# A change to a kernel

A Trainium2 kernel in Tile. Each change is traced through the code before it is run; then its result is given, and at the end why.

## The inputs

From the reference program:

~~~python
D_MODEL = 2048
BATCH = 1
SEQ = 256
DEPTH = 1
CHUNK = 64
Q_BLOCK = 128
EPS = 1e-6
ROPE_THETA = 10000.0
RET_HEADS = 8
RET_QK_DIM = 128
RET_V_DIM = 256
RET_QK_W = RET_HEADS * RET_QK_DIM
RET_V_W = RET_HEADS * RET_V_DIM
MLA_HEADS = 16
Q_LORA = 512
KV_LORA = 512
QK_NOPE = 128
QK_ROPE = 64
V_HEAD = 128
MLA_QK_DIM = QK_NOPE + QK_ROPE
MLA_V_W = MLA_HEADS * V_HEAD
D_FF = 4 * D_MODEL
IN_SPLITS = (RET_QK_W, RET_QK_W, RET_V_W, RET_V_W, Q_LORA, KV_LORA, QK_ROPE, D_MODEL, D_MODEL)
N_IN = sum(IN_SPLITS)
kernel_name = "hybrid_retention_mla_gated_encoder"
_drawn_inputs = setup_inputs
def setup_inputs(seed: int = 0) -> dict:
    key = jax.random.key(seed)
    ks = jax.random.split(key, 20)
    f32 = jnp.float32
    def nrm(k, shape, fan_in):
        return jax.random.normal(k, shape, f32) * (fan_in ** -0.5)
    def gain(k, shape):
        return 1.0 + 0.02 * jax.random.normal(k, shape, f32)
    x = jax.random.normal(ks[0], (BATCH, SEQ, D_MODEL), f32)
    start = jax.random.randint(ks[1], (BATCH, 1), 0, 4096, dtype=jnp.int32)
    positions = (start + jnp.arange(SEQ, dtype=jnp.int32)[None, :]).astype(jnp.int32)
    return {
        "x": x,
        "positions": positions,
        "norm_mix_g": gain(ks[2], (DEPTH, D_MODEL)),
        "w_in": nrm(ks[3], (DEPTH, D_MODEL, N_IN), D_MODEL),
        "ret_norm_g": gain(ks[4], (DEPTH, RET_V_W)),
        "w_ret_o": nrm(ks[5], (DEPTH, RET_V_W, D_MODEL), RET_V_W),
        "q_a_norm_g": gain(ks[6], (DEPTH, Q_LORA)),
        "w_q_b": nrm(ks[7], (DEPTH, Q_LORA, MLA_HEADS * MLA_QK_DIM), Q_LORA),
        "kv_a_norm_g": gain(ks[8], (DEPTH, KV_LORA)),
        "w_kv_b": nrm(ks[9], (DEPTH, KV_LORA, MLA_HEADS * (QK_NOPE + V_HEAD)), KV_LORA),
        "w_mla_o": nrm(ks[10], (DEPTH, MLA_V_W, D_MODEL), MLA_V_W),
        "w_out": nrm(ks[11], (DEPTH, D_MODEL, D_MODEL), D_MODEL),
        "norm_mlp_g": gain(ks[12], (DEPTH, D_MODEL)),
        "w_up": nrm(ks[13], (DEPTH, D_MODEL, D_FF), D_MODEL),
        "w_down": nrm(ks[14], (DEPTH, D_FF, D_MODEL), D_FF),
        "norm_f_g": gain(ks[15], (D_MODEL,)),
    }
def setup_inputs(seed=0):
    import zlib
    import numpy as np
    out = dict(_drawn_inputs(seed))
    spreads = {}
    factors = {'norm_mix_g': 3.887,
     'ret_norm_g': 22.912,
     'q_a_norm_g': 24.533,
     'kv_a_norm_g': 26.908,
     'norm_mlp_g': 12.366,
     'norm_f_g': 20.905}
    for name, (base, spread) in spreads.items():
        noise = np.random.default_rng([zlib.crc32(name.encode()), seed]).standard_normal(out[name].shape)
        drawn = base * np.exp(spread * noise) if base else spread * noise
        out[name] = __import__('jax').numpy.asarray(drawn.astype(out[name].dtype))
    for name, factor in factors.items():
        out[name] = (out[name] * factor).astype(out[name].dtype)
    return out
~~~

## The kernel

This version passes the check below. Parts that the changes do not touch are left out, as marked.

~~~python
import math
from contextlib import ExitStack
import numpy as np
import concourse.bass as bass
import concourse.bacc as bacc
import concourse.tile as tile
from concourse import mybir
from concourse._compat import with_exitstack
from concourse.bass_utils import run_bass_kernel_spmd
F32 = mybir.dt.float32
F32R = mybir.dt.float32r
BF16 = mybir.dt.bfloat16
I32 = mybir.dt.int32
AF = mybir.ActivationFunctionType
ALU = mybir.AluOpType
P = 128
S = 256
D = 2048
KT = D // P
LORA = 512
LT = LORA // P
RH = 8
MH = 16
CHUNK = 64
DFF = 8192
FT = DFF // P
SU = 4
SJ = KT // 2
ST = SU * 1024 // P
EARLY, LATE = 3, 2
SSF = 68
EPS = 1e-6
QK_SCALE = float(192.0 ** -0.5)
LOWEST = -3.4e38
WARM = 8
MASKED = -3.0e38
MAGIC = 12582912.0
INV_2PI = float(np.float32(1.0 / (2.0 * math.pi)))
C1 = 6.25
C2 = 17.0 / 512.0
C3 = float(np.float32(2.0 * math.pi - C1 - C2))
PI_F = 3.1415925
V_MIX, V_RET, V_QA, V_KV, V_MLP, V_INV = 0, 16, 32, 36, 40, 56
N_VEC = 60
LEAD = S + 3 * P
LEAD_TILES = (0, 6, 11)
LEAD_CHUNKS = (0, 1, 2, 4, 6, 8, 11, 14, 16)
C_ID, C_MASK = 0, 128
N_CONST = 512
def _consts():
    c = np.zeros((P, N_CONST), np.float32)
    c[:, C_ID : C_ID + P] = np.eye(P)
    p = np.arange(P)
    own = np.where(p[None, :] // CHUNK <= p[:, None] // CHUNK, 0.0, MASKED)
    c[:, C_MASK : C_MASK + 128] = own
    c[:, C_MASK + 256 : C_MASK + 384] = own
    return c
def _rope_cols():
    c = np.zeros((P, 4), np.float32)
    p = np.arange(P)
    inv64 = (10000.0 ** (-np.arange(64, dtype=np.float64) / 64)).astype(np.float32)
    inv32 = (10000.0 ** (-np.arange(32, dtype=np.float64) / 32)).astype(np.float32)
    c[:, 0] = np.tile(inv64, 2)
    c[:, 1] = np.tile(inv32, 4)
    c[:, 2] = np.where(p < 64, 1.0, -1.0)
    c[:, 3] = np.where(p % 64 < 32, 1.0, -1.0)
    return c
def _decay():
    lg = np.log(1.0 - 2.0 ** (-5.0 - np.arange(RH)))[None, :, None, None]
    m = np.arange(P)[:, None, None, None]
    n = np.arange(P)[None, None, None, :]
    diag = np.where(
        n // CHUNK < m // CHUNK, 0.0, np.exp(lg * np.abs(n - m))
    )
    diag = np.where(n // CHUNK > m // CHUNK, np.exp(lg * (n - m)), diag)
    off = np.exp(lg * (n + P - m))
    d = np.concatenate([diag, off], axis=2) * 128.0 ** -0.5
    return np.ascontiguousarray(d.reshape(P, RH, 256).astype(np.float32))
@with_exitstack
def block_kernel(ctx: ExitStack, tc: tile.TileContext, A):
    nc = tc.nc
    V, SC, G, PE = nc.vector, nc.scalar, nc.gpsimd, nc.tensor
    act = ctx.enter_context(tc.tile_pool(name="act", bufs=6))
    wp = ctx.enter_context(tc.tile_pool(name="wp", bufs=3))
    cp = ctx.enter_context(tc.tile_pool(name="cp", bufs=1))
    sm = ctx.enter_context(tc.tile_pool(name="sm", bufs=2))
    pmm = ctx.enter_context(tc.tile_pool(name="pmm", bufs=4, space=bass.MemoryType.PSUM))
    pat = ctx.enter_context(tc.tile_pool(name="pat", bufs=4, space=bass.MemoryType.PSUM))
    def big(name, dt=F32, shape=(P, KT, S)):
        return act.tile(list(shape), dt, tag="act16", name=name)
    class Pair:
        def __init__(self, name):
            self.t = [big(f"{name}{i}", F32R, (P, KT // 2, 2, S)) for i in range(2)]
        def both(self, k):
            return self.t[k // 8][:, k % 8].rearrange("p j n -> p (j n)")
        def hi(self, k, sl=slice(None)):
            return self.t[k // 8][:, k % 8, 0, sl]
        def lo(self, k, sl=slice(None)):
            return self.t[k // 8][:, k % 8, 1, sl]
        def span(self, k, n):
            b = self.t[k // 8][:, k % 8 : k % 8 + n]
            return b[:, :, 0], b[:, :, 1]
    class Lora:
        def __init__(self, t):
            self.t = t
        def both(self, k):
            return self.t[:, k].rearrange("p j n -> p (j n)")
        def hi(self, k, sl=slice(None)):
            return self.t[:, k, 0, sl]
        def lo(self, k, sl=slice(None)):
            return self.t[:, k, 1, sl]
    def mmps(name):
        return pmm.tile([P, 512], F32, tag="mm", name=name)
    def atps(name):
        return pat.tile([P, 512], F32, tag="at", name=name)
    uid = [0]
    def wtile(kind, shape):
        uid[0] += 1
        dt, bufs = (F32, 5) if kind == "raw" else (F32R, 4)
        return wp.tile(shape, dt, tag=kind, bufs=bufs, name=f"{kind}{uid[0]}")
    def weights(src, shape):
        raw, hi, lo = (wtile(kind, shape) for kind in ("raw", "hi", "lo"))
        load = nc.sync.dma_start(raw, src)
        if uid[0] < 40:
            tc.keep_in_program_order(load)
        SC.copy(hi, raw)
        V.tensor_tensor(out=lo, in0=raw, in1=hi.bitcast(F32), op=ALU.subtract)
        return hi, lo
    HK = KT // 2
    def t_pass1(out, w, x, k0, n, start):
        for k in range(n):
            PE.matmul(out, w[0][:, k], x.both(k0 + k), start=start and k == 0, stop=False)
    def t_pass2(out, w, x, k0, n, stop):
        for k in range(n):
            PE.matmul(out[:, :S], w[1][:, k], x.hi(k0 + k), start=False, stop=stop and k == n - 1)
    def t_half(out, src, x, half):
        w = weights(src[:, half * HK : (half + 1) * HK], [P, HK, P])
        t_pass1(out, w, x, half * HK, HK, half == 0)
        t_pass2(out, w, x, half * HK, HK, half == 1)
    def t_unit(out, src, x):
        ws = [weights(src[:, half * HK : (half + 1) * HK], [P, HK, P]) for half in range(2)]
        for half, w in enumerate(ws):
            t_pass1(out, w, x, half * HK, HK, half == 0)
        for half, w in enumerate(ws):
            t_pass2(out, w, x, half * HK, HK, half == 1)
    def lora_pair(src, x):
        hi, lo = weights(src, [P, 2, LT, P])
        ps = mmps(f"lt{uid[0]}")
        for i in range(2):
            out = ps[:, i * S : (i + 1) * S]
            for k in range(LT):
                PE.matmul(out, hi[:, i, k], x.hi(k), start=k == 0, stop=False)
                PE.matmul(out, hi[:, i, k], x.lo(k), start=False, stop=False)
            for k in range(LT):
                PE.matmul(out, lo[:, i, k], x.hi(k), start=False, stop=k == LT - 1)
            yield i, out
    def n_unit(outs, src, x, k0, nk, start, stop):
        for kh in range(0, nk, 2):
            w = weights(src[:, kh : kh + 2], [P, 2, 512])
            first, last = start and kh == 0, stop and kh == nk - 2
            for t, out in enumerate(outs):
                n_tile(out, w, x, t, k0 + kh, 2, first, last)
    def n_tile(out, w, x, t, k0, nk, start, stop):
        ts = slice(t * P, (t + 1) * P)
        for k in range(nk):
            PE.matmul(out, x.hi(k0 + k, ts), w[0][:, k], start=start and k == 0, stop=False)
            PE.matmul(out, x.lo(k0 + k, ts), w[0][:, k], start=False, stop=False)
        for k in range(nk):
            PE.matmul(out, x.hi(k0 + k, ts), w[1][:, k], start=False, stop=stop and k == nk - 1)
    PRODUCTS = ((3, 0, 0), (4, 0, 1), (2, 1, 0), (5, 1, 1), (6, 2, 0), (1, 2, 1), (7, 3, 0))
    class Combos:
        FORM = {2: 0, 5: 1, 6: 2, 4: 3}
        RAW = {1: (1, 0), 3: (0, 1), 7: (1, 1)}
        def __init__(self, name, pair):
            self.name, self.pair, self.t = name, pair, []
        def make(self, c):
            if c % 2 == 0:
                self.t.append(big(f"{self.name}{c // 2}", F32R, (P, KT // 4, 2, 4, P)))
            x, q = wtile("raw", [P, 2, 2, 2, P]), wtile("raw", [P, 2, 4, P])
            hi, lo = self.pair.span(4 * c, 4)
            xs = x.rearrange("p j k t n -> p (j k) (t n)")
            V.tensor_tensor(out=xs, in0=hi.bitcast(F32), in1=lo.bitcast(F32), op=ALU.add)
            a11, a12, a21, a22 = (x[:, :, k, t] for t in range(2) for k in range(2))
            a2, a5, a6, a4 = (q[:, :, f] for f in range(4))
            V.tensor_tensor(out=a2, in0=a11, in1=a12, op=ALU.subtract)
            V.tensor_tensor(out=a5, in0=a11, in1=a21, op=ALU.subtract)
            V.tensor_tensor(out=a6, in0=a2, in1=a21, op=ALU.subtract)
            V.tensor_tensor(out=a4, in0=a6, in1=a22, op=ALU.add)
            o = self.t[-1][:, c % 2 * 2 : c % 2 * 2 + 2]
            split(o[:, :, 0], o[:, :, 1], q)
        def get(self, f, j):
            if f in self.RAW:
                k, t = self.RAW[f]
                ts = slice(t * P, (t + 1) * P)
                return self.pair.hi(2 * j + k, ts), self.pair.lo(2 * j + k, ts)
            o = self.t[j // 4][:, j % 4]
            return o[:, 0, self.FORM[f]], o[:, 1, self.FORM[f]]
    def s_step(qs, src, x, j, between):
        rb = wtile("raw", [P, 2, 512])
        ra = zp.tile([P, 2, 512], F32, tag="sraw", bufs=2, name=f"sraw{uid[0]}")
        nc.sync.dma_start(ra, src[:, :2])
        nc.sync.dma_start(rb, src[:, 2:])
        fa, fb = (forms[:, 2 * (j % 2) + i] for i in range(2))
        G.tensor_tensor(out=fa, in0=rb[:, 1:].to_broadcast([P, 2, 512]), in1=ra, op=ALU.add)
        V.tensor_tensor(out=fb[:, 0], in0=fa[:, 0], in1=ra[:, 1], op=ALU.add)
        V.tensor_tensor(out=fb[:, 1], in0=fb[:, 0], in1=rb[:, 0], op=ALU.add)
        ws = []
        for i, r in enumerate((ra, fa, fb, rb[:, :1])):
            if i:
                hi, lo = (
                    zp.tile([P, r.shape[1], 512], F32R, tag=kind, bufs=5, name=f"{kind}{uid[0]}{i}")
                    for kind in ("shi", "slo")
                )
            else:
                hi, lo = (wtile(kind, [P, 2, 512]) for kind in ("hi", "lo"))
            split(hi, lo, r)
            ws.append((hi, lo))
        for n, (f, i, o) in enumerate(PRODUCTS):
            if n == 4:
                between()
            (ah, al), (hi, lo) = x.get(f, j), ws[i]
            first, last = j == 0, j == SJ - 1
            PE.matmul(qs[f], ah, hi[:, o], start=first, stop=False)
            PE.matmul(qs[f], al, hi[:, o], start=False, stop=False)
            PE.matmul(qs[f], ah, lo[:, o], start=False, stop=last)
    def s_end(qs, out, tmp):
        t3, e, f = (tmp[:, i] for i in range(3))
        c11, c12, c21, c22 = (out[:, t, c] for t in range(2) for c in range(2))
        def tt(o, a, b, op=ALU.add):
            V.tensor_tensor(out=o, in0=a, in1=b, op=op)
        SC.copy(t3, qs[3])
        tt(e, qs[6], t3)
        tt(f, qs[2], e, ALU.subtract)
        tt(c21, qs[4], f)
        tt(c11, qs[5], f)
        tt(e, e, qs[5], ALU.subtract)
        tt(c12, qs[1], e)
        tt(c22, qs[7], t3)
    def join(out, ps):
        t = sm.tile([P, S], F32, tag="join", bufs=2, name="join")
        SC.copy(t, ps[:, S:])
        V.tensor_tensor(out=out, in0=ps[:, :S], in1=t, op=ALU.add)
    def joined(ps):
        t = sm.tile([P, S], F32, tag="val", bufs=2, name="val")
        join(t, ps)
        return t
    def split(hi, lo, val, scale=None):
        if scale is None:
            SC.copy(hi, val)
            V.tensor_tensor(out=lo, in0=val, in1=hi.bitcast(F32), op=ALU.subtract)
        else:
            SC.activation(hi, val, AF.Copy, scale=scale)
            V.scalar_tensor_tensor(
                lo, in0=val, scalar=scale, in1=hi.bitcast(F32), op0=ALU.mult, op1=ALU.subtract
            )
    ones = cp.tile([P, P], F32, name="ones")
    G.memset(ones, 1.0)
    negh = cp.tile([P, 2], F32, name="negh")
    G.memset(negh, -0.5)
    halfpi = cp.tile([P, 1], F32, name="halfpi")
    G.memset(halfpi, math.pi / 2.0)
    warm = cp.tile([P, 1], F32, name="warm")
    SC.activation(warm, halfpi, AF.Copy)
    rctx = ExitStack()
    rope_pool = rctx.enter_context(tc.tile_pool(name="rope", bufs=2))
    cold = rope_pool.tile([P, 512], BF16, tag="cold", bufs=1, name="cold")
    V.memset(cold, 0.0)
    spin = atps("spin")
    for _ in range(WARM):
        PE.matmul(spin, cold[:, :P], cold, start=True, stop=True)
    ictx = ExitStack()
    ip = ictx.enter_context(tc.tile_pool(name="ip", bufs=1))
    def mm3(out, st, mv, start=True, stop=True):
        (sh, sl), (mh, ml) = st, mv
        PE.matmul(out, sh, mh, start=start, stop=False)
        PE.matmul(out, sh, ml, start=False, stop=False)
        PE.matmul(out, sl, mh, start=False, stop=stop)
    lead = [act.tile([P, 4096], F32, tag="act16", name=f"lead{i}") for i in range(3)]
    vec0 = lead[0][:, :N_VEC]
    x = Pair("x")
    posi = ip.tile([P, S], I32, name="posi")
    firsts = [mmps(f"first{j}") for j in range(3)]
    def lead_at(k):
        i = sum(k >= b for b in LEAD_TILES[1:])
        return lead[i], (N_VEC if i == 0 else 0) + (k - LEAD_TILES[i]) * LEAD
    def lead_x(k):
        t, o = lead_at(k)
        return t[:, o : o + S]
    wt = {}
    for k0, k1 in zip(LEAD_CHUNKS, LEAD_CHUNKS[1:]):
        n = k1 - k0
        hs = slice(k0 % HK, k0 % HK + n)
        if k0 % HK == 0:
            wt = [[wtile(kind, [P, HK, P]) for kind in ("hi", "lo")] for j in range(3)]
        t, o = lead_at(k0)
        d = N_VEC + k0 * LEAD
        skip = N_VEC if k0 == 0 else 0
        tc.keep_in_program_order(
            nc.sync.dma_start(t[:, o - skip : o + n * LEAD], A["lead"][:, d - skip : d + n * LEAD])
        )
        if k0 == 1:
            nc.sync.dma_start(posi, A["positions"].partition_broadcast(P))
        blk = t[:, o : o + n * LEAD].rearrange("p (k c) -> p k c", c=LEAD)
        for k in range(k0, k1):
            split(x.hi(k), x.lo(k), lead_x(k), scale=vec0[:, V_MIX + k : V_MIX + k + 1])
        for j, (hi, lo) in enumerate(wt):
            split(hi[:, hs], lo[:, hs], blk[:, :, S + j * P : S + (j + 1) * P])
        for ps, (hi, lo) in zip(firsts, wt):
            w = hi[:, hs], lo[:, hs]
            t_pass1(ps, w, x, k0, n, k0 == 0)
            t_pass2(ps, w, x, k0, n, k1 == KT)
    vec = cp.tile([P, N_VEC], F32, name="vec")
    tc.keep_in_program_order(G.tensor_copy(vec, vec0))
    posf = ip.tile([P, S], F32, name="posf")
    tc.keep_in_program_order(G.tensor_copy(posf, posi))
    angs = []
    def angles(j):
        ang = ip.tile([P, S], F32, name=f"ang{j}")
        G.tensor_scalar(ang, posf, vec[:, V_INV + j : V_INV + j + 1], None, op0=ALU.mult)
        kk = ip.tile([P, S], F32, name=f"kk{j}")
        step = ip.tile([P, S], F32, tag="step", name=f"step{j}")
        for _ in range(2):
            G.tensor_scalar(kk, ang, INV_2PI, MAGIC, op0=ALU.mult, op1=ALU.add)
            G.tensor_scalar(kk, kk, MAGIC, None, op0=ALU.subtract)
            for cc in (C1, C2, C3):
                G.tensor_scalar(step, kk, cc, None, op0=ALU.mult)
                G.tensor_tensor(out=ang, in0=ang, in1=step, op=ALU.subtract)
        V.tensor_scalar(ang, ang, PI_F, -PI_F, op0=ALU.min, op1=ALU.max)
        V.scalar_tensor_tensor(kk, in0=ang, scalar=-1.0, in1=ang, op0=ALU.mult, op1=ALU.max)
        angs.append((ang, kk))
    angles(0)
    early = ip.tile([P, 6, S], F32, name="early")
    for j in range(3):
        join(early[:, j], firsts[j])
    con = cp.tile([P, N_CONST], F32, name="con")
    tc.keep_in_program_order(nc.sync.dma_start(con, A["con"]))
    ident = con[:, C_ID : C_ID + P]
    mask = con[:, C_MASK : C_MASK + 384]
    def rms(out, ss, n, width):
        V.tensor_scalar(out, ss, 1.0 / n, EPS, op0=ALU.mult, op1=ALU.add)
        G.tensor_tensor(out=out, in0=out, in1=negh[:, :width], op=ALU.pow)
# ... lines 342 to 345 left out
    xn = ip.tile([P, 2, D], F32, name="xn")
    ssx = ip.tile([P, 2], F32, name="ssx")
    def load_x(t):
        tc.keep_in_program_order(nc.sync.dma_start(xn[:, t], A["x"][t * P : (t + 1) * P]))
        SC.activation(xn[:, t], xn[:, t], AF.Square, accum_out=ssx[:, t : t + 1])
# ... lines 351 to 358 left out
    rx = cp.tile([P, 2], F32, name="rx")
    rms(rx, ssx, D, 2)
    rr = ip.tile([P, 2, P], F32, name="rr")
# ... lines 362 to 366 left out
    rxb = rope_pool.tile([P, S], F32, tag="rxb", bufs=1, name="rxb")
    V.tensor_copy(rxb, pb[:, :S])
    tabs = []
    def table(j):
        ang, kk = angs[j]
        sgn = vec[:, V_INV + 2 + j : V_INV + 3 + j]
        cos, sin = (
            (ip if j == 0 else rope_pool).tile([P, S], F32, tag=f"{name}{j}", bufs=1, name=f"{name}{j}")
            for name in ("cos", "sin")
        )
        tc.keep_in_program_order(SC.activation(sin, ang, AF.Sin, scale=sgn))
        tc.keep_in_program_order(SC.activation(cos, kk, AF.Sin, scale=-1.0, bias=halfpi))
# ... lines 379 to 385 left out
    def rope(out, ps, cos, sin, step):
        tmp = rope_pool.tile([P, S], F32, tag="rope", name="rope")
        for d in range(0, P, step):
            s = d + step if (d // step) % 2 == 0 else d - step
            V.tensor_tensor(
                out=tmp[d : d + step], in0=ps[s : s + step], in1=sin[s : s + step], op=ALU.mult
            )
        V.tensor_tensor(out=out, in0=ps, in1=cos, op=ALU.mult)
        V.tensor_tensor(out=out, in0=out, in1=tmp, op=ALU.add)
    qk = big("qk", shape=(P, 2, RH, S))
    for u in range(6, 2 * RH):
        ps = mmps(f"qk{u}")
# ... lines 398 to 410 left out
    def gate(out, ps):
        join(out, ps)
        V.tensor_tensor(out=out, in0=out, in1=rxb, op=ALU.mult)
        SC.activation(out, out, AF.Sigmoid)
    def gate_unit(i):
        pg = mmps(f"gr{i}")
        t_unit(pg, A["w_gret"][i], x)
        gate(m1[:, i], pg)
    with tc.tile_pool(name="rp", bufs=1) as rp:
        dec = rp.tile([P, RH, 256], F32, name="dec")
        nc.sync.dma_start(dec, A["dec"])
        preps, sgs, sds, ons = {}, {}, {}, {}
        def ret_gate(u):
            h, j = divmod(u, 2)
            if j == 0:
                sgs[h] = rp.tile([P, 2, S], F32, tag="sg", bufs=2, name=f"sg{h}")
            pg = mmps(f"rg{u}")
            t_unit(pg, A["w_rg"][u], x)
            o = sgs[h][:, j]
            join(o, pg)
            V.tensor_tensor(out=o, in0=o, in1=rxb, op=ALU.mult)
            SC.activation(o, o, AF.Silu)
        def ret_prep(h):
            q, k = qk[:, 0, h], qk[:, 1, h]
            qs = rp.tile([P, 2, S], F32R, tag="qs", bufs=2, name=f"qs{h}")
            ks = rp.tile([P, 2, P], F32R, tag="ks", bufs=2, name=f"ks{h}")
            vs = rp.tile([P, 2, 2, S], F32R, tag="vs", bufs=2, name=f"vs{h}")
            split(ks[:, 0], ks[:, 1], k[:, :P])
            split(qs[:, 0], qs[:, 1], q)
            split(vs[:, 0], vs[:, 1], rv[:, :, h * S : (h + 1) * S])
            preps[h] = qs, ks, vs
        def ret_scores(h):
            q, k = qk[:, 0, h], qk[:, 1, h]
            qs, ks, _ = preps[h]
            pS = atps(f"rs{h}")
            mm3(pS[:, :S], (ks[:, 0], ks[:, 1]), (qs[:, 0], qs[:, 1]))
            PE.matmul(pS[:, S:384], k[:, P:], q[:, P:], start=True, stop=True)
            sd = rp.tile([P, 384], F32, tag="sd", bufs=2, name=f"sd{h}")
            V.tensor_tensor(out=sd[:, :S], in0=pS[:, :S], in1=dec[:, h], op=ALU.mult)
            V.tensor_tensor(out=sd[:, S:], in0=pS[:, S:384], in1=dec[:, h, :P], op=ALU.mult)
            sp = rp.tile([P, 2, 384], F32R, tag="sp", bufs=2, name=f"sp{h}")
            split(sp[:, 0], sp[:, 1], sd)
            sds[h] = sp
        def ret_values(h):
# ... lines 455 to 462 left out
            on = rp.tile([P, 2, S], F32, tag="on", bufs=2, name=f"on{h}")
            mv = rp.tile([P, 2, 2], F32, tag="mv", bufs=2, name=f"mv{h}")
            rs = rp.tile([P, 2], F32, tag="rs", bufs=2, name=f"rsd{h}")
            for t in range(2):
                st = rp.tile([P, 6], F32, tag="st", bufs=2, name=f"st{h}{t}")
# ... lines 468 to 515 left out
        py = mmps(f"yr{i}")
        t_unit(py, A["w_ret_o"][i], ry)
        V.tensor_tensor(out=m1[:, i], in0=joined(py), in1=m1[:, i], op=ALU.mult)
    with ExitStack() as mctx:
        cc = big("cc", F32R, shape=(P, 2 * LT, 2, S))
        kpe = rope_pool.tile([P, S], F32, tag="kpe", bufs=1, name="kpe")
        lp = ExitStack()
        lpool = lp.enter_context(tc.tile_pool(name="lp", bufs=1))
        def lora_norm(s, parts):
            n = len(parts) // 2
            cn = lpool.tile([P, 2, LORA], F32, name=f"cn{s}")
            ss = lpool.tile([P, 2, n], F32, name=f"ss{s}")
# ... lines 528 to 532 left out
            r = lpool.tile([P, 2], F32, name=f"rc{s}")
# ... lines 534 to 542 left out
        def lora_turn(s, cn):
            for jj in range(2):
                pT = atps(f"lt{s}{jj}")
                for j in range(2):
                    k = 2 * jj + j
                    g = (V_QA, V_KV)[s] + k
                    for t in range(2):
                        o = j * S + t * P
                        PE.transpose(pT[:, o : o + P], cn[:, t, k * P : (k + 1) * P], ident)
                    o = cc[:, LT * s + k]
                    split(o[:, 0], o[:, 1], pT[:, j * S : (j + 1) * S], scale=vec[:, g : g + 1])
# ... lines 554 to 567 left out
        kn = lpool.tile([P, 2, 2, 64], F32, name="kn")
# ... lines 569 to 573 left out
        for i in range(KT):
# ... lines 575 to 577 left out
            if i == 0:
# ... lines 579 to 584 left out
                mp = mctx.enter_context(tc.tile_pool(name="mp", bufs=1))
# ... lines 586 to 590 left out
        def mla_scores(h):
# ... lines 592 to 599 left out
            pr = mp.tile([P, 384], F32, tag="pr", bufs=3, name=f"pr{h}")
            mx = mp.tile([P, 4], F32, tag="mx", bufs=4, name=f"mx{h}")
# ... lines 602 to 616 left out
        def mla_turn(h):
            pr = probs[h]
            pT = atps(f"mt{h}")
            for b in range(3):
                PE.transpose(pT[:, b * P : (b + 1) * P], pr[:, b * P : (b + 1) * P], ident)
            pt = mp.tile([P, P], F32, tag="pt", bufs=2, name=f"pt{h}")
            SC.copy(pt, pT[:, S:384])
            pp = mp.tile([P, 2, S], F32R, tag="pp", bufs=2, name=f"pp{h}")
            split(pp[:, 0], pp[:, 1], pT[:, :S])
            probs[h] = pt, pp
# ... lines 627 to 642 left out
        def mla_projections(g):
            j0 = 2 * (g % 2)
            for i, ps in lora_pair(A["w_qpe"][g // 2, :, j0 : j0 + 2], cq):
                pe = mp.tile([P, S], F32, tag="pe", bufs=3, name=f"pe{g}{i}")
# ... lines 647 to 651 left out
            for jj in range(2):
                js = slice(2 * jj, 2 * jj + 2)
                qh = []
                for i, ps in lora_pair(A["w_qn"][g, :, js], cq):
                    h = 4 * g + 2 * jj + i
                    q0 = mp.tile([P, P], F32, tag="q0", bufs=6, name=f"q0{h}")
                    qs = mp.tile([P, 2, P], F32R, tag="qs", bufs=6, name=f"qs{h}")
# ... lines 659 to 662 left out
                for i, ps in lora_pair(A["w_kn"][g, :, js], ckv):
                    h = 4 * g + 2 * jj + i
                    k0 = mp.tile([P, P], F32, tag="k0", bufs=6, name=f"k0{h}")
                    ks = mp.tile([P, 2, S], F32R, tag="ks", bufs=6, name=f"ks{h}")
# ... lines 667 to 676 left out
            v1 = mp.tile([P, 512], F32, tag="v1", bufs=2, name=f"v1{g}")
            SC.copy(v1, pss[1])
            heads[g, "v"] = vs, v1
        def mla_out_begin():
# ... lines 681 to 688 left out
            for i in range(4):
                w = weights(A["w_mla_o"][i][:, HK : HK + 4], [P, 4, P])
                t_pass1(mo[i], w, my, HK, 4, False)
                t_pass2(mo[i], w, my, HK, 4, False)
                yield
            for i in range(4):
                w = weights(A["w_mla_o"][i][:, 12:], [P, 4, P])
                mo[i] = mo[i], w
                t_pass1(mo[i][0], (w[0][:, :2], w[1][:, :2]), my, 12, 2, False)
                t_pass2(mo[i][0], (w[0][:, :2], w[1][:, :2]), my, 12, 2, False)
                yield
        SLOTS = (
            ((0, 2, 4, 6), (4, 6, 8, 10), (6, 8, 10, 12)),
            ((0, 1, 2, 3), (4, 5, 7, 8), (6, 7, 9, 10)),
        )
        def mla_attention(g):
            plan = {}
            slots = SLOTS[g == 3]
            for fn, when in zip((mla_scores, mla_turn, mla_values), slots):
                for i in range(4):
                    plan.setdefault(when[i], []).append((fn, 4 * g + i))
            for slot in range(max(plan) + 1):
                for fn, h in plan.get(slot, ()):
                    fn(h)
                yield
        def interleave(a, b):
            for _ in a:
                next(b, None)
            for _ in b:
                pass
        for g in range(4):
            interleave(mla_projections(g), mla_attention(g - 1) if g else iter(()))
        interleave(mla_out_begin(), mla_attention(3))
        for i in range(KT):
            if i in mo:
                pm, w = mo[i]
                t_pass1(pm, (w[0][:, 2:], w[1][:, 2:]), my, 14, 2, False)
                t_pass2(pm, (w[0][:, 2:], w[1][:, 2:]), my, 14, 2, True)
            else:
                pm = mmps(f"mo{i}")
                t_unit(pm, A["w_mla_o"][i], my)
            t = joined(pm)
            V.tensor_tensor(out=t, in0=t, in1=gm[:, i], op=ALU.mult)
            V.tensor_tensor(out=t, in0=t, in1=m1[:, i], op=ALU.add)
            split(mg.hi(i), mg.lo(i), t)
    rctx.close()
    hn = big("hn", shape=(P, 2, D))
    nc.sync.dma_start(hn, A["x"].rearrange("(t p) d -> p t d", p=P))
    hT = Pair("hT")
    def mlp_turn(c):
        for jj in range(2):
            pT = atps(f"ht{c}{jj}")
            for j in range(2):
                kt = 4 * c + 2 * jj + j
                for t in range(2):
                    o = j * S + t * P
                    PE.transpose(pT[:, o : o + P], hn[:, t, kt * P : (kt + 1) * P], ident)
                g = vec[:, V_MLP + kt : V_MLP + kt + 1]
                split(hT.hi(kt), hT.lo(kt), pT[:, j * S : (j + 1) * S], scale=g)
    hp = ctx.enter_context(tc.tile_pool(name="hp", bufs=1))
    zctx = ExitStack()
    zp = zctx.enter_context(tc.tile_pool(name="zp", bufs=1))
    hidd = ctx.enter_context(tc.tile_pool(name="hidd", bufs=1, space=bass.MemoryType.DRAM))
    hc = Combos("hc", hT)
    ssh = cp.tile([P, 2, 4], F32, name="ssh")
    rh2 = cp.tile([P, 2], F32, name="rh2")
    for c in range(4):
        cs = slice(c * 512, (c + 1) * 512)
        pss = [mmps(f"wo{c}{t}") for t in range(2)]
        for kq in range(4):
            n_unit(pss, A["w_out"][4 * c + kq], mg, 4 * kq, 4, kq == 0, kq == 3)
            if kq == 0 and c:
                mlp_turn(c - 1)
        if c in (1, 2):
            hc.make(c - 1)
        for t in range(2):
            V.tensor_tensor(out=hn[:, t, cs], in0=pss[t], in1=hn[:, t, cs], op=ALU.add)
            SC.activation(pss[t], hn[:, t, cs], AF.Square, accum_out=ssh[:, t, c : c + 1])
    for t in range(2):
        V.reduce_sum(rh2[:, t : t + 1], ssh[:, t], axis=mybir.AxisListType.X)
    V.tensor_scalar(rh2, rh2, 1.0 / D, EPS, op0=ALU.mult, op1=ALU.add)
    V.reciprocal(rh2, rh2)
    hid = [hidd.tile([P, 2, S], F32, name=f"hid{i}") for i in range(FT // 2)]
    zo = big("zo", shape=(P, 2, 4, 512))
    def store(pair, n, t):
        SC.activation(t, t, AF.Square)
        SC.dma_start(hid[pair][:, n : n + t.shape[1]], t)
    def square(pair, ps):
        t = zp.tile([P, 2, S], F32, tag="hs", bufs=2, name=f"hs{pair}")
        SC.activation(t, ps.rearrange("p (j n) -> p j n", j=2), AF.Relu)
        store(pair, 0, t)
    def square_sum(pair, n, ps):
        t = zp.tile([P, 2, S], F32, tag="hs", bufs=2, name=f"hs{pair}{n}")
        SC.copy(t, ps.rearrange("p (j n) -> p j n", j=2))
        G.tensor_tensor(out=t[:, 0], in0=t[:, 0], in1=t[:, 1], op=ALU.add)
        SC.activation(t[:, :1], t[:, :1], AF.Relu)
        store(pair, n, t[:, :1])
    def s_units():
        turns = []
        for u in range(SU):
            qs = {f: (mmps if f in (3, 4, 2, 5) else atps)(f"zs{u}{f}") for f in range(1, 8)}
            for j in range(SJ):
                s_step(qs, A["w_up_s"][u, j], hc, j, turns.pop(0) if turns and j else lambda: None)
                yield
            s_end(qs, zo[:, 0].rearrange("p (t c) n -> p t c n", t=2), zo[:, 1])
            def turn(u, jj):
                pT = atps(f"zt{u}{jj}")
                for j in range(2):
                    kt = 2 * jj + j
                    for t in range(2):
                        o = j * S + t * P
                        src = zo[:, 0, 2 * t + kt // 4, kt % 4 * P : kt % 4 * P + P]
                        PE.transpose(pT[:, o : o + P], src, ident)
                square(4 * u + jj, pT)
            turns = [lambda u=u, jj=jj: turn(u, jj) for jj in range(4)]
        for fn in turns:
            yield
            fn()
    forms = None
    steps = s_units()
    early = [atps(f"z{i}") for i in range(EARLY)]
    for i, pz in enumerate(early):
        t_half(pz, A["w_up"][i], hT, 0)
        if i == 0:
            mlp_turn(3)
            keep = hidd.tile([P, 2, D], F32, name="hnkeep")
            SC.dma_start(keep, hn)
            hc.make(2)
            forms = big("forms", shape=(P, 4, 2, 512))
    for i, pz in enumerate(early):
        t_half(pz, A["w_up"][i], hT, 1)
        square_sum((ST + i) // 2, i % 2, pz)
        if i == 0:
            hc.make(3)
    done = 0
    for i in range(EARLY, FT - ST):
        while done < SU * SJ and done * (FT - ST - EARLY - LATE) <= (i - EARLY) * SU * SJ:
            next(steps)
            done += 1
        pz = atps(f"z{i}")
        t_half(pz, A["w_up"][i], hT, 0)
        t_half(pz, A["w_up"][i], hT, 1)
        square_sum((ST + i) // 2, i % 2, pz)
    for _ in steps:
        pass
    hn = big("hn2", shape=(P, 2, D))
    nc.sync.dma_start(hn, keep)
    zctx.close()
    jp = ctx.enter_context(tc.tile_pool(name="jp", bufs=1))
    pd = [[(mmps if t == 0 else atps)(f"dn{t}{c}") for c in range(4)] for t in range(2)]
    ssf = cp.tile([P, 2, SSF], F32, name="ssf")
    rf = cp.tile([P, 2], F32, name="rf")
    LAST = 2
    def down(i, t, c, w, hs):
        (hi, lo), (dh, dl) = w, hs
        ts = slice(t * P, (t + 1) * P)
        ws = slice(c % 2 * 512, c % 2 * 512 + 512)
        out = pd[t][c]
        end = i == FT - 1
        mm = tc.keep_in_program_order if i >= FT - LAST else (lambda ins: ins)
        mm(PE.matmul(out, dh[:, ts], hi[:, ws], start=i == 0, stop=False))
        mm(PE.matmul(out, dh[:, ts], lo[:, ws], start=False, stop=False))
        mm(PE.matmul(out, dl[:, ts], hi[:, ws], start=False, stop=end))
    tail = []
    for n, i in enumerate((*range(ST, FT), *range(ST))):
        if n % 2 == 0:
            hl = hp.tile([P, 2, S], F32, tag="hl", bufs=3, name=f"hl{i}")
            G.dma_start(hl, hid[i // 2])
        dh = hp.tile([P, S], F32R, tag="dh", bufs=3, name=f"dh{i}")
        dl = hp.tile([P, S], F32R, tag="dl", bufs=3, name=f"dl{i}")
        split(dh, dl, hl[:, i % 2])
        ws = []
        for half in range(2):
            w = weights(A["w_down"][i][:, half * 1024 : (half + 1) * 1024], [P, 1024])
            ws.append(w)
            if n < FT - LAST:
                for t in range(2):
                    for c in (2 * half, 2 * half + 1):
                        down(n, t, c, w, (dh, dl))
        if n >= FT - LAST:
            tail.append((n, ws, (dh, dl)))
    gf = big("gf", shape=(P, D))
    nc.sync.dma_start(gf, A["norm_f_g"].partition_broadcast(P))
    for t in range(2):
        for c in range(4):
            for i, ws, hs in tail:
                down(i, t, c, ws[c // 2], hs)
    def finish(t, c, lo, hi, n):
        h = hn[:, t, c * 512 + lo : c * 512 + hi]
        ps = pd[t][c][:, lo:hi]
        V.scalar_tensor_tensor(h, in0=ps, scalar=rh2[:, t : t + 1], in1=h, op0=ALU.mult, op1=ALU.add)
        junk = jp.tile([P, 512], F32, tag="junk", bufs=2, name=f"junk{t}{n}")
        SC.activation(junk[:, lo:hi], h, AF.Square, accum_out=ssf[:, t, n : n + 1])
        if c < 2:
            G.tensor_tensor(out=h, in0=h, in1=gf[:, c * 512 : (c + 1) * 512], op=ALU.mult)
    def normalize(t):
        r = rf[:, t : t + 1]
        for n in (3, 4):
            V.scalar_tensor_tensor(
                r, in0=ssf[:, t, n : n + 1], scalar=1.0 / D, in1=r, op0=ALU.mult, op1=ALU.add
            )
        G.tensor_tensor(out=r, in0=r, in1=negh[:, :1], op=ALU.pow)
        for c in (2, 0, 3, 1):
            cs = slice(c * 512, (c + 1) * 512)
            o = hn[:, t, cs]
            if c < 2:
                SC.activation(o, o, AF.Copy, scale=r)
            else:
                V.scalar_tensor_tensor(o, in0=o, scalar=r, in1=gf[:, cs], op0=ALU.mult, op1=ALU.mult)
            nc.sync.dma_start(A["out"][t * P : (t + 1) * P, cs], o)
    for t in range(2):
        r = rf[:, t : t + 1]
# ... lines 901 to 903 left out
        finish(t, 3, 256, 512, 4)
        V.reduce_sum(r, ssf[:, t, :3], axis=mybir.AxisListType.X)
        V.tensor_scalar(r, r, 1.0 / D, EPS, op0=ALU.mult, op1=ALU.add)
    normalize(0)
    normalize(1)
def _t_units(w):
    k, n = w.shape
    return np.ascontiguousarray(w.reshape(k // P, P, n // P, P).transpose(2, 1, 0, 3))
def _n_units(w):
    k, n = w.shape
    u = w.reshape(k // 512, 4, P, n // 512, 512).transpose(3, 0, 2, 1, 4)
    return np.ascontiguousarray(u.reshape(-1, P, 4, 512))
def _s_steps(w):
    k, n = w.shape
    b = w.reshape(k // 256, 2, P, n // 1024, 2, 512)
    q = np.stack([b[:, 0, :, :, 1], b[:, 1, :, :, 0], b[:, 1, :, :, 1], b[:, 0, :, :, 0]], axis=3)
    return np.ascontiguousarray(q.transpose(2, 0, 1, 3, 4))
def _cols(v):
    return np.asarray(v).reshape(-1, P).T
def kernel(x, positions, norm_mix_g, w_in, ret_norm_g, w_ret_o, q_a_norm_g, w_q_b,
# ... lines 924 to 930 left out
    def four(w):
        u = _t_units(np.ascontiguousarray(w).reshape(LORA, -1))
        return np.ascontiguousarray(u.reshape(-1, 4, P, LT, P).transpose(0, 2, 1, 3, 4))
# ... lines 934 to 959 left out
        "w_up_s": _s_steps(np.asarray(w_up)[0][:, : SU * 1024]),
# ... lines 961 to 965 left out
    A = {
        n: nc.dram_tensor(n, a.shape, mybir.dt.from_np(a.dtype), kind="ExternalInput").ap()
        for n, a in ins.items()
    }
    A["out"] = nc.dram_tensor("out", (S, D), F32, kind="ExternalOutput").ap()
# ... lines 971 to 975 left out
~~~

## The check

Each version is built for the chip and then run in the instruction-level simulator with its race detector on. The run must end, and the outputs must be finite and agree with the reference within bounds. A version can fail by a data race, a semaphore race, a deadlock, NaN or inf, wrong values, a read of memory that it has not written, or a refusal by the build. The simulator fills memory that was never written with NaN and refuses most reads of bytes that still belong to an earlier tile. Tile gives a tile its slot at its first write; tiles of one tag take their slots in the order in which the code first writes them, while other ready work may be reordered; a deadlock over slots is found when the kernel is built.

## Change 1, to the kernel above

~~~diff
--- before.py
+++ after.py
@@ -28,6 +28,8 @@
 SJ = KT // 2
 ST = SU * 1024 // P
 EARLY, LATE = 3, 2
+AHEAD = 5
+MANUAL = {getattr(mybir.EngineType, n) for n in ('Activation', 'DVE', 'PE', 'SP', 'Pool')}
 SSF = 68
 EPS = 1e-6
 QK_SCALE = float(192.0 ** -0.5)
@@ -195,47 +197,68 @@
                 return self.pair.hi(2 * j + k, ts), self.pair.lo(2 * j + k, ts)
             o = self.t[j // 4][:, j % 4]
             return o[:, 0, self.FORM[f]], o[:, 1, self.FORM[f]]
-    def s_step(qs, src, x, j, between):
-        rb = wtile("raw", [P, 2, 512])
-        ra = zp.tile([P, 2, 512], F32, tag="sraw", bufs=2, name=f"sraw{uid[0]}")
-        nc.sync.dma_start(ra, src[:, :2])
-        nc.sync.dma_start(rb, src[:, 2:])
-        fa, fb = (forms[:, 2 * (j % 2) + i] for i in range(2))
-        G.tensor_tensor(out=fa, in0=rb[:, 1:].to_broadcast([P, 2, 512]), in1=ra, op=ALU.add)
-        V.tensor_tensor(out=fb[:, 0], in0=fa[:, 0], in1=ra[:, 1], op=ALU.add)
-        V.tensor_tensor(out=fb[:, 1], in0=fb[:, 0], in1=rb[:, 0], op=ALU.add)
-        ws = []
-        for i, r in enumerate((ra, fa, fb, rb[:, :1])):
-            if i:
+    class Step:
+        def __init__(self, qs, src, x, j, between, end):
+            self.qs, self.src, self.x, self.j, self.between, self.end = qs, src, x, j, between, end
+            self.ws = {}
+        def load(self, part):
+            if part:
+                return
+            self.rb = wtile("raw", [P, 2, 512])
+            self.ra = zp.tile([P, 2, 512], F32, tag="sraw", bufs=3, name=f"sraw{uid[0]}")
+            nc.sync.dma_start(self.ra, self.src[:, :2])
+            nc.sync.dma_start(self.rb, self.src[:, 2:])
+            self.fa, self.fb = (forms[:, 2 * (self.j % 2) + i] for i in range(2))
+            G.tensor_tensor(
+                out=self.fa, in0=self.rb[:, 1:].to_broadcast([P, 2, 512]), in1=self.ra, op=ALU.add
+            )
+        def prep(self, part):
+            r = (self.ra, self.fa, self.fb, self.rb[:, :1])[part]
+            if part:
+                n = r.shape[1]
                 hi, lo = (
-                    zp.tile([P, r.shape[1], 512], F32R, tag=kind, bufs=5, name=f"{kind}{uid[0]}{i}")
+                    zp.tile([P, n, 512], F32R, tag=f"{kind}{n}", bufs=3 * n - 2, name=f"{kind}{uid[0]}{part}")
                     for kind in ("shi", "slo")
                 )
             else:
                 hi, lo = (wtile(kind, [P, 2, 512]) for kind in ("hi", "lo"))
             split(hi, lo, r)
-            ws.append((hi, lo))
-        for n, (f, i, o) in enumerate(PRODUCTS):
-            if n == 4:
-                between()
-            (ah, al), (hi, lo) = x.get(f, j), ws[i]
-            first, last = j == 0, j == SJ - 1
-            PE.matmul(qs[f], ah, hi[:, o], start=first, stop=False)
-            PE.matmul(qs[f], al, hi[:, o], start=False, stop=False)
-            PE.matmul(qs[f], ah, lo[:, o], start=False, stop=last)
+            self.ws[part] = hi, lo
+            if part == 0:
+                V.tensor_tensor(out=self.fb[:, 0], in0=self.fa[:, 0], in1=self.ra[:, 1], op=ALU.add)
+                V.tensor_tensor(out=self.fb[:, 1], in0=self.fb[:, 0], in1=self.rb[:, 0], op=ALU.add)
+        def mm(self, part):
+            if part == 0 and self.j == 0:
+                self.qs.update({f: (mmps if f in (3, 4, 2, 5) else atps)(f"zs{uid[0]}{f}") for f in (3, 4, 2, 5, 6, 1, 7)})
+            if part == 2:
+                self.between()
+            hi, lo = self.ws.pop(part)
+            first, last = self.j == 0, self.j == SJ - 1
+            for f, i, o in PRODUCTS:
+                if i == part:
+                    ah, al = self.x.get(f, self.j)
+                    q = self.qs[f]
+                    PE.matmul(q, ah, hi[:, o], start=first, stop=False)
+                    PE.matmul(q, al, hi[:, o], start=False, stop=False)
+                    PE.matmul(q, ah, lo[:, o], start=False, stop=last)
+            if part == 3 and last:
+                self.end()
     def s_end(qs, out, tmp):
-        t3, e, f = (tmp[:, i] for i in range(3))
+        t3, e, f, q5 = (tmp[:, i] for i in range(4))
         c11, c12, c21, c22 = (out[:, t, c] for t in range(2) for c in range(2))
-        def tt(o, a, b, op=ALU.add):
-            V.tensor_tensor(out=o, in0=a, in1=b, op=op)
+        def tt(eng, o, a, b, op=ALU.add):
+            eng.tensor_tensor(out=o, in0=a, in1=b, op=op)
         SC.copy(t3, qs[3])
-        tt(e, qs[6], t3)
-        tt(f, qs[2], e, ALU.subtract)
-        tt(c21, qs[4], f)
-        tt(c11, qs[5], f)
-        tt(e, e, qs[5], ALU.subtract)
-        tt(c12, qs[1], e)
-        tt(c22, qs[7], t3)
+        tt(V, e, qs[6], t3)
+        SC.copy(q5, qs[5])
+        tt(V, f, qs[2], e, ALU.subtract)
+        SC.copy(c12, qs[1])
+        tt(V, c21, qs[4], f)
+        SC.copy(c22, qs[7])
+        tt(G, c11, q5, f)
+        tt(G, e, e, q5, ALU.subtract)
+        tt(G, c12, c12, e)
+        tt(G, c22, c22, t3)
     def join(out, ps):
         t = sm.tile([P, S], F32, tag="join", bufs=2, name="join")
         SC.copy(t, ps[:, S:])
@@ -774,63 +797,108 @@
         SC.activation(t, t, AF.Square)
         SC.dma_start(hid[pair][:, n : n + t.shape[1]], t)
     def square(pair, ps):
-        t = zp.tile([P, 2, S], F32, tag="hs", bufs=2, name=f"hs{pair}")
+        t = zp.tile([P, 2, S], F32, tag="hs", bufs=3, name=f"hs{pair}")
         SC.activation(t, ps.rearrange("p (j n) -> p j n", j=2), AF.Relu)
         store(pair, 0, t)
-    def square_sum(pair, n, ps):
-        t = zp.tile([P, 2, S], F32, tag="hs", bufs=2, name=f"hs{pair}{n}")
-        SC.copy(t, ps.rearrange("p (j n) -> p j n", j=2))
-        G.tensor_tensor(out=t[:, 0], in0=t[:, 0], in1=t[:, 1], op=ALU.add)
-        SC.activation(t[:, :1], t[:, :1], AF.Relu)
-        store(pair, n, t[:, :1])
-    def s_units():
-        turns = []
-        for u in range(SU):
-            qs = {f: (mmps if f in (3, 4, 2, 5) else atps)(f"zs{u}{f}") for f in range(1, 8)}
-            for j in range(SJ):
-                s_step(qs, A["w_up_s"][u, j], hc, j, turns.pop(0) if turns and j else lambda: None)
-                yield
+    later = []
+    class Unit:
+        def __init__(self, i, order, between=None):
+            self.i, self.order, self.between, self.raw, self.ws = i, order, between, {}, {}
+        def load(self, part):
+            self.raw[part] = wtile("raw", [P, HK, P])
+            nc.sync.dma_start(self.raw[part], A["w_up"][self.i][:, part * HK : (part + 1) * HK])
+        def prep(self, part):
+            hi, lo = (wtile(kind, [P, HK, P]) for kind in ("hi", "lo"))
+            split(hi, lo, self.raw.pop(part))
+            self.ws[part] = hi, lo
+        def mm(self, part):
+            if part == 0:
+                self.ps = atps(f"z{self.i}")
+            w = self.ws.pop(part)
+            t_pass1(self.ps, w, hT, part * HK, HK, part == 0)
+            t_pass2(self.ps, w, hT, part * HK, HK, part == 1)
+            if part:
+                self.evict()
+            if self.between:
+                self.between(part)
+        def evict(self):
+            pair, n = divmod(ST + self.i, 2)
+            t = zp.tile([P, 2, S], F32, tag="hs", bufs=3, name=f"hs{pair}{n}")
+            SC.copy(t, self.ps.rearrange("p (j n) -> p j n", j=2))
+            G.tensor_tensor(out=t[:, 0], in0=t[:, 0], in1=t[:, 1], op=ALU.add)
+            def rest():
+                SC.activation(t[:, :1], t[:, :1], AF.Relu)
+                store(pair, n, t[:, :1])
+            later.append([2, rest])
+    turns = []
+    def turn(u, jj):
+        pT = atps(f"zt{u}{jj}")
+        for j in range(2):
+            kt = 2 * jj + j
+            for t in range(2):
+                o = j * S + t * P
+                src = zo[:, 0, 2 * t + kt // 4, kt % 4 * P : kt % 4 * P + P]
+                PE.transpose(pT[:, o : o + P], src, ident)
+        square(4 * u + jj, pT)
+    def step(u, j, qs):
+        def end():
             s_end(qs, zo[:, 0].rearrange("p (t c) n -> p t c n", t=2), zo[:, 1])
-            def turn(u, jj):
-                pT = atps(f"zt{u}{jj}")
-                for j in range(2):
-                    kt = 2 * jj + j
-                    for t in range(2):
-                        o = j * S + t * P
-                        src = zo[:, 0, 2 * t + kt // 4, kt % 4 * P : kt % 4 * P + P]
-                        PE.transpose(pT[:, o : o + P], src, ident)
-                square(4 * u + jj, pT)
-            turns = [lambda u=u, jj=jj: turn(u, jj) for jj in range(4)]
-        for fn in turns:
-            yield
-            fn()
+            turns.extend(lambda jj=jj: turn(u, jj) for jj in range(4))
+        def between():
+            if turns and j:
+                turns.pop(0)()
+        return Step(qs, A["w_up_s"][u, j], hc, j, between, end)
+    def drain(n):
+        def fn(part):
+            for _ in range(n[part]):
+                turns.pop(0)()
+        return fn
+    early = [Unit(i, 0) for i in range(EARLY)]
+    parts = [(e, h) for h in range(2) for e in early]
+    done = 0
+    qs = [{} for _ in range(SU)]
+    for i in range(EARLY, FT - ST - LATE):
+        while done < SU * SJ and done * (FT - ST - EARLY - LATE) <= (i - EARLY) * SU * SJ:
+            u, j = divmod(done, SJ)
+            st = step(u, j, qs[u])
+            parts += [(st, h) for h in range(4)]
+            done += 1
+        un = Unit(i, 0)
+        parts += [(un, 0), (un, 1)]
+    while done < SU * SJ:
+        u, j = divmod(done, SJ)
+        st = step(u, j, qs[u])
+        parts += [(st, h) for h in range(4)]
+        done += 1
+    for n, i in enumerate(range(FT - ST - LATE, FT - ST)):
+        un = Unit(i, 0, drain(((0, 1), (1, 2))[n]))
+        parts += [(un, 0), (un, 1)]
     forms = None
-    steps = s_units()
-    early = [atps(f"z{i}") for i in range(EARLY)]
-    for i, pz in enumerate(early):
-        t_half(pz, A["w_up"][i], hT, 0)
-        if i == 0:
-            mlp_turn(3)
-            keep = hidd.tile([P, 2, D], F32, name="hnkeep")
-            SC.dma_start(keep, hn)
-            hc.make(2)
-            forms = big("forms", shape=(P, 4, 2, 512))
-    for i, pz in enumerate(early):
-        t_half(pz, A["w_up"][i], hT, 1)
-        square_sum((ST + i) // 2, i % 2, pz)
-        if i == 0:
-            hc.make(3)
-    done = 0
-    for i in range(EARLY, FT - ST):
-        while done < SU * SJ and done * (FT - ST - EARLY - LATE) <= (i - EARLY) * SU * SJ:
-            next(steps)
-            done += 1
-        pz = atps(f"z{i}")
-        t_half(pz, A["w_up"][i], hT, 0)
-        t_half(pz, A["w_up"][i], hT, 1)
-        square_sum((ST + i) // 2, i % 2, pz)
-    for _ in steps:
-        pass
+    loaded = prepped = 0
+    with tc.manual_schedule(engines=MANUAL):
+        for n, (it, h) in enumerate(parts):
+            ahead = AHEAD if n else 1
+            while loaded < min(len(parts), n + ahead + 3):
+                parts[loaded][0].load(parts[loaded][1])
+                loaded += 1
+            while prepped < min(len(parts), n + ahead + 1):
+                parts[prepped][0].prep(parts[prepped][1])
+                prepped += 1
+            it.mm(h)
+            if n == 0:
+                mlp_turn(3)
+                keep = hidd.tile([P, 2, D], F32, name="hnkeep")
+                SC.dma_start(keep, hn)
+                forms = big("forms", shape=(P, 4, 2, 512))
+            elif n in (1, 2):
+                hc.make(n + 1)
+            for entry in list(later):
+                entry[0] -= 1
+                if entry[0] < 0:
+                    later.remove(entry)
+                    entry[1]()
+        for entry in later:
+            entry[1]()
     hn = big("hn2", shape=(P, 2, D))
     nc.sync.dma_start(hn, keep)
     zctx.close()
~~~

### Trace

1. Hunks in order.
 - Constants `AHEAD = 5` and `MANUAL`.
 - `s_step` becomes class `Step` (`load`, `prep`, `mm`). `sraw` goes from 2 to 3 bufs. `shi`/`slo` (5 bufs) become `shi2`/`slo2` (4) and `shi1`/`slo1` (1). PSUM `zs` tiles are created at `mm(0)` of j 0.
 - `s_end` adds `q5 = tmp[:, 3]` and moves four adds to GpSimd.
 - `hs` goes from 2 to 3 bufs; `square_sum` becomes `Unit.evict` with a deferred `rest`.
 - A part list runs under `tc.manual_schedule`, with loads up to n+7, preps up to n+5, then `mm(n)`. `forms`, `keep`, `mlp_turn(3)` and `hc.make` move into its first trips.

2. Part list. Parts 0..5 are (e0,0)(e1,0)(e2,0)(e0,1)(e1,1)(e2,1). Units 3..29 follow, with step d placed before unit 3+ceil(27d/32): step 0 before unit 3, step 1 before unit 4, steps 6 and 7 both before unit 9. Other pairs are 12/13, 19/20 and 25/26. Step 31 has ceil 27, so the second `while` places it after unit 29. All 32 steps and 32 units occur once. No pair crosses a boundary of u (7/8, 15/16, 23/24).

3. Is `forms` None when a step loads? Trip 0 has `ahead` 1 and loads indices 0..3, all units. `forms = big(...)` runs at its end. Trip 1 loads indices up to 8, and index 6 is the first step. The name is bound in time.

4. act16 slots (6). On entry: hn, hT0, hT1, hc0, and mg0, mg1, whose last reads are the `w_out` matmuls. `forms` is now written first (GpSimd, trip 1), then hc1 by `make(2)`; these take mg's two slots. `zo` is first written in `s_end` and takes hn's slot, released by `mlp_turn(3)` and the `keep` DMA. Six live tiles, so no wait on a later event.

5. Data for the early parts. Parts 0..2 read hT k 0..7, written by turns 0 and 1. Parts 3..5 read k 8..15, the last four by `mlp_turn(3)` at trip 0. `make(2)` reads k 8..11 and `make(3)` reads 12..15, in trips 1 and 2, before step j 4 reads hc1. Written before read.

6. Can in-order queues lock over `hi`/`lo` (4 slots)? Trip 1 preps parts 2..6 before `mm(1)`, so parts 1..6 would need six tiles. ScalarE stops at hi5 until `mm(1)` and at hi6 until `mm(2)`. TensorE's order is mm0, turn 3, mm1, mm2; mm1 and mm2 need hi1, hi2 and PSUM `z1`, `z2`. The `at` order is z0, ht30, ht31, z1, z2; z2 needs ht30, whose split precedes part 2's prep on ScalarE and VectorE. TensorE moves, so the stall ends. In steady state six consecutive parts hold three `hi` tiles.

7. `raw` (5 slots). Before `make(2)` the order is r0..r5, rb6, then x, q. rb6 needs r1 free, which prep 1 gives in trip 0; x and q need r0..r5 released, all earlier on ScalarE/VectorE. rb6 lives until prep 9, leaving four for x, q, x, q. Later, at load p, the live set is rb(p-6), U(p-2), U(p-1), rb(p): four. `sraw` frees at prep part 0 and fits 3.

8. `shi2`/`shi1`. A window with a step pair, S1 S2 S3 S0 S1 S2, holds four `shi2`, which fits. `shi1` has one slot: in a pair, the second S3 is prepped at the trip of the first S2 (trip n-1), before `mm(n)` of the first S3. ScalarE stops until `mm(n)`. Could `mm(n)` need something behind that stop? At trip n-1 `between` writes `zt`, whose reader `square` sits behind the stop. But `mm(n)` writes q7, already held since first j is 6, 4, 3, 1, never 0. The transposes need only an `at` slot from a z evicted earlier. TensorE finishes `mm(n)`, so no cycle.

9. PSUM. `mm` holds q3, q4, q2, q5 (4 of 4); `at` holds q6, q1, q7 plus one for z or zt. For the next u, S0 waits for `s_end`'s reads. ScalarE's `s_end` copies follow preps of U0 U1 S0 S1 S2 only, which need no matmul later than the trip itself. Each accumulator has its own bank; the first matmul has `start=first`, per bank, so no group clears another's bits, as the Trainium skill's PSUM page describes zero regions.

10. `s_end` arithmetic. e=q6+t3, f=q2-e, c21=q4+f, c11=q5+f, e=e-q5, c12=q1+e, c22=q7+t3: identical to before. GpSimd operands are q5, f, e, t3, c12, c22, all in `zo` in SBUF; the PSUM page forbids GpSimd any PSUM operand, and `SC.copy(q5, qs[5])`, `SC.copy(c12, qs[1])`, `SC.copy(c22, qs[7])` take the PSUM reads away. `tmp` has four entries, so index 3 is in range.

11. `forms` reuse. fa of step j overwrites that of j-2, whose S2 is at p-8 or earlier. The load at trip p-7 follows preps to p-3. fb is written in `prep(0)` and read in `prep(2)`. In order.

12. Turns. Four per u: popped at j 1..4 of the next u. For u 3, `drain` pops 0+1 and 1+2, in total 4. `zo` is not rewritten before its readers.

13. `hs` (3). Early evicts at trips 3, 4, 5 fill three; the first `rest` runs at trip 5, as the counter goes 2,1,0,-1. At the end, ScalarE's order is E30, T0, T1, E31, T2, T3, then rest30. E30 is held past E31. Would E31 need E30's slot? Slots come from a free pool, so E31 takes T0's, T2 T1's, T3 T2's; each has all its accesses earlier. A strict rotation would lock here, but the allocator is described as a free pool. It closes on that.

14. fa for p waits for DMAs whose raw slots preps already free, and for the act16 slot and the earlier readers of `forms` (steps 4 and 11); evict's add lies before its `rest`. No cycle.

15. Space. zp before: 8+40+4 = 52 KiB; after: 12+36+6 = 54 KiB. In bytes: act 98304, wp 53248, sm 4096, hp 12288, zp 55296, printed cp about 3416: 226648. The old sum, 224600, already exceeds 208 KiB and builds, so the limit here is not that carved value; against the full 229376, before any reserve is taken off, some 2.7 KiB remain. Left-out cp lines could add a little.

16. Weighing. No ordering, value or unwritten read fails. The riskiest new access is E31's write to `hs` while E30 waits for its `rest`; T0's completed store releases a slot. Next are the one-slot `shi1`, closed by q7 already being held, and the 2 KiB growth. Forecast: it passes, with slot behaviour under the manual order as the residual risk.

Verdict before the run: it passes the check (chance of passing: 76 in 100).

### Result

The version passed the check.

## Why change 1 passed

A near version was refused by the build:

~~~text
AssertionError: In a pool, same tags must have the same bufs, align_bytes and offset, but bufs 2 != 3 or align_bytes 32 != 32 or offset None != None for hs
  line 849, in between: turns.pop(0)()
  line 846, in <lambda>: turns.extend(lambda jj=jj: turn(u, jj) for jj in range(4))
  line 842, in turn: square(4 * u + jj, pT)
  line 800, in square: t = zp.tile([P, 2, S], F32, tag="hs", bufs=2, name=f"hs{pair}")
~~~

From that version to this one:

~~~diff
--- before.py
+++ after.py
@@ -798,5 +798,5 @@
         SC.dma_start(hid[pair][:, n : n + t.shape[1]], t)
     def square(pair, ps):
-        t = zp.tile([P, 2, S], F32, tag="hs", bufs=2, name=f"hs{pair}")
+        t = zp.tile([P, 2, S], F32, tag="hs", bufs=3, name=f"hs{pair}")
         SC.activation(t, ps.rearrange("p (j n) -> p j n", j=2), AF.Relu)
         store(pair, 0, t)
~~~

The place where it most easily breaks is the `hs` tag, which two functions allocate: `square` for the transposed outputs and `Unit.evict` for the unit sums. `evict` asks for `bufs=3`. The near version left `square` at `bufs=2`, and the build stopped at that `zp.tile` line with "bufs 2 != 3", reached through `turns.pop(0)()` in `between`. The rule comes from the message: in one pool, tiles of one tag must state the same bufs. Here both sites say `bufs=3`, so the assertion has nothing to object to.

Three slots also fit the order in which the tiles live. `later.append([2, rest])` delays each `rest` by two trips, except the last unit's, which runs right after the loop. The early evicts at trips 3, 4 and 5 all write before the first `rest`, which runs at the end of trip 5, so three tiles are open. At the end, unit 30's tile is open across all four `square` tiles and unit 31's evict. That holds if a finished `square` tile gives up its slot while unit 30 keeps its own, which the pass bears out. The near run shows only the refusal. Two slots at both sites were not run.

On a chip. No chip run of this version is shown, and a pass in the simulator leaves that open.

The trace in hindsight. The forecast was right. Step 13 decided most: its `hs` sequence, recounted, is correct, but it rested on reading the allocator as a free pool; the pass settles that doubt for this order. It never compared the two `hs` sites, although step 1 recorded the new count.

False: step 1, "moves four adds to GpSimd"; three adds and one subtract move. Step 7, "rb(p-6), U(p-2), U(p-1), rb(p): four"; at that load preps have reached p-3, the last reader of rb(p-6), so three remain to be read. Neither changes the verdict. Step 10's list of GpSimd operands leaves out `c11`, an output that also lies in `zo`.

Step 15's total recounts to 226648 bytes; it left open the omitted lines, and the build's acceptance settles the space.

To carry over. When a change raises `bufs` for a tag, find every `tile()` call with that tag in the pool and check that all state the same count, then count the tiles open at once under any deferred last use.
